# A change to a kernel

A Trainium2 kernel in raw Bass. Each change is traced through the code before it is run; then its result is given, and at the end why.

## The inputs

From the reference program:

~~~python
D_MODEL = 1024
BATCH = 1
SEQ = 512
DEPTH = 1
DEC_BATCH = 8
DEC_SEQ = 1
PAST_LEN = 2048
PAGE_SIZE = 128
MLA_HEADS = 16
Q_LORA = 384
KV_LORA = 256
NOPE_DIM = 64
ROPE_DIM = 32
V_DIM = 64
ROPE_THETA = 10000.0
Q_BLOCK = 128
SM_SCALE = 1.0 / math.sqrt(NOPE_DIM + ROPE_DIM)
SSM_EXPAND = 2
D_INNER = SSM_EXPAND * D_MODEL
SSM_HEAD_DIM = 64
SSM_HEADS = D_INNER // SSM_HEAD_DIM
SSM_GROUPS = 8
HEADS_PER_GROUP = SSM_HEADS // SSM_GROUPS
D_STATE = 128
CONV_W = 4
CONV_DIM = D_INNER + 2 * SSM_GROUPS * D_STATE
SSD_CHUNK = 128
D_FF = 4 * D_MODEL
EPS = 1e-6
IN_SPLITS = (Q_LORA, KV_LORA, ROPE_DIM, D_INNER, CONV_DIM, SSM_HEADS, D_MODEL, D_MODEL)
D_IN_PROJ = sum(IN_SPLITS)
kernel_name = "hybrid_mla_ssd_gated_decode_step"
~~~

The reference program's inputs, by name, type and shape:

~~~text
x_prompt: float32 [1, 512, 1024]
x_sample: float32 [8, 1, 1024]
cache_kv_latent: float32 [1, 160, 128, 256]
cache_k_rope: float32 [1, 160, 128, 32]
state_ssm: float32 [1, 8, 32, 64, 128]
state_conv: float32 [1, 8, 3, 4096]
page_table: int32 [8, 16]
w_in: float32 [1, 1024, 8896]
g_pre_mix: float32 [1, 1024]
g_q: float32 [1, 384]
w_uq: float32 [1, 384, 16, 96]
g_kv: float32 [1, 256]
w_uk: float32 [1, 256, 16, 64]
w_uv: float32 [1, 256, 16, 64]
w_conv: float32 [1, 4, 4096]
b_conv: float32 [1, 4096]
dt_bias: float32 [1, 32]
a_log: float32 [1, 32]
d_skip: float32 [1, 32]
g_ssm: float32 [1, 2048]
w_br_attn: float32 [1, 1024, 1024]
w_br_ssm: float32 [1, 2048, 1024]
w_out: float32 [1, 1024, 1024]
g_post_mix: float32 [1, 1024]
g_pre_mlp: float32 [1, 1024]
w_up: float32 [1, 1024, 4096]
w_down: float32 [1, 4096, 1024]
g_post_mlp: float32 [1, 1024]
~~~

## The kernel

This version passes the check below. Parts that the changes do not touch are left out, as marked.

~~~python
import numpy as np
import concourse.bass as bass
from concourse import mybir
from contextlib import ExitStack
F32 = mybir.dt.float32
F32R = mybir.dt.float32r
I32 = mybir.dt.int32
ALU = mybir.AluOpType
ACT = mybir.ActivationFunctionType
AX = mybir.AxisListType
P = 128
D_MODEL, SEQ, NB = 1024, 512, 8
T = SEQ + NB
HALF = T // 2
PAST, PAGE = 2048, 128
HEADS, Q_LORA, KV_LORA, NOPE, ROPE, V_DIM = 16, 384, 256, 64, 32, 64
D_INNER, SSM_HEADS, GROUPS, STATE, CONV_W = 2048, 32, 8, 128, 4
HPG = SSM_HEADS // GROUPS
CONV_DIM = D_INNER + 2 * GROUPS * STATE
D_FF = 4096
EPS = 1e-6
SM_SCALE = 1.0 / float(np.sqrt(NOPE + ROPE))
NEG = -1e30
CHUNK = 128
NCH = SEQ // CHUNK
KT = D_MODEL // P
TOKT = 65
N_PHYS = 160
PAGES = PAST // PAGE
KPAGE = KV_LORA + ROPE
RAWW = 3 + SEQ + 4 * NB
CONVW = RAWW - 3
# ... lines 33 to 46 stand in the diff
LIN_D = LIN_C + len(FIRST_LIN) + 7 * len(STEADY_LIN) + len(LAST_LIN)
LIN_OV = LIN_D + NB * len(ROW_LIN)
LIN_E = LIN_OV + 1
LIN_F = LIN_E + KT
LIN_N = LIN_F + KT
# ... lines 52 to 60 left out
class Place:
    def __init__(self, index, slot, turn):
        self.index, self.slot, self.turn = index, slot, turn
    def next(self):
        return Place(self.index + 1, 1 - self.slot, self.turn + self.slot)
def fixed(n):
    return Place(n, n % 2, n // 2)
# ... lines 68 to 76 left out
def c_lin(i, name):
    return c_place(LIN_C, FIRST_LIN, STEADY_LIN, LAST_LIN, i, name)
def c_chunk(i, name):
    return c_place(CH_C, FIRST_CH, STEADY_CH, LAST_CH, i, name)
# ... lines 81 to 83 left out
    def link(self, ins):
        self.local += 1
        ins.then_inc(self.sem, 1)
        self.eng.wait_ge(self.sem, self.i * self.per + (self.base + self.local))
# ... lines 88 to 91 left out
        assert self.local == self.per, f"links per iteration: {self.local}, stated {self.per}"
        self.base += trips * self.per
        self.local, self.i, self.per = 0, 0, 0
SMALL = {}
# ... lines 96 to 102 stand in the diff
    pt_done pt_ready pv_done o_ready a_row a_seg a_ecs a_exp y_done state_ready state_out
    yg_ready sqg_ready g_stat g_diag g_val g_hi g_ready z_tanh groups_over
    oa_hi oa_ready pg_k0 pg_k1 pg_r qb_ready sc_done s_bias s_exp  ga_tanh gb_tanh
    bias_row top_row m_row m_col s_own s_mix p_tr p_row o_lat o_row o_sum o_done olat_hi_s olat_ready ov_hi ov_ready mg_val mg_hi mg_ready
    x_sum mix_sum x2_sum acc_sum mix_sq x_again n_stat n_diag x2_val x2_sq h_val h_hi h_ready relu_a f_hi f_ready acc_sq y_val y_out""".split()
def _lay_small():
    at = 0
    for name, n in (("gpre", 8), ("gq", 3), ("gkv", 2), ("gssm", 16), ("gpost", 8), ("gpremlp", 8),
                    ("gpostmlp", 8), ("dskip", 16), ("dtbias", 1), ("alog", 1), ("conv", 8 * 4 * 5)):
# ... lines 112 to 115 left out
def build_layer(nc, d, o):
    ctx = ExitStack()
    with ctx:
# ... lines 119 to 122 left out
        w_stage = sb("w_stage", [P, 2, 1024])
# ... lines 124 to 127 left out
        mid_hi = sb("mid_hi", [P, KT, T], F32R)
        mid_lo = sb("mid_lo", [P, KT, T], F32R)
# ... lines 130 to 136 left out
        ident = sb("ident", [P, P])
# ... lines 138 to 141 left out
        ones = sb("ones", [P, P])
        rows = sb("rows", [P, 2, NCH, SSM_HEADS])
        cs3 = sb("cs3", [SSM_HEADS, SEQ + 16])
# ... lines 145 to 150 left out
        ckv_s = sb("ckv_s", [P, 2, NB])
# ... lines 152 to 155 left out
        diag_flat = sb("diag", [P, T])
# ... lines 157 to 160 left out
        ahead = sb("ahead", [SSM_HEADS, 1])
# ... lines 162 to 169 left out
        sq = part(KT * T, "p (k t) -> p k t", k=KT)
        lat = part(5 * T, "p (k t) -> p k t", k=5)
        dtw = part(5 * T, "p (k t) -> p k t", k=5)
        at[0] = 0
        raw = part(4 * RAWW, "p (k t) -> p k t", k=4)
        Kt = part(2 * T, "p (h t) -> p h t", h=2)
# ... lines 176 to 181 left out
        state = part(256)
# ... lines 183 to 192 left out
        V = part(512, "p (c v) -> p c v", c=NCH)
        Pq = part(1024, "p (u s) -> p u s", u=2)
        PT = part(512)
        sS = part(2048, "p (t b n) -> p t b n", t=2, b=NB)
# ... lines 197 to 221 left out
        lin = ctx.enter_context(nc.psum_tensor("lin", [P, 2, 2, 512], F32))
        Pb = ctx.enter_context(nc.psum_tensor("Pb", [P, 4, 512], F32))
        def small_of(name, k=0):
            a, _ = SMALL[name]
            return small[:, bass.ds(k + a, 1)] if not isinstance(k, int) else small[:, a + k:a + k + 1]
# ... lines 227 to 234 left out
        def spread(ap2, n):
            p_, a_ = ap2.shape
            return ap2.rearrange("p (a o) -> p a o", o=1).to_broadcast([p_, a_, n])
        def repeat(ap2, n):
            p_, a_ = ap2.shape
            return ap2.rearrange("p (o a) -> p o a", o=1).to_broadcast([p_, n, a_])
        S = {n: sem(n) for n in SEMAPHORES}
        block = ctx.enter_context(nc.Block())
        @block.sync
        def _(sp):
# ... lines 245 to 260 left out
            for dst, name in ((small, "small"), (ident, "ident"), (ropet, "ropet"), (amask, "amask"),
                              (smask, "smask")):
                sp.dma_start(dst[:, :], d[name]).then_inc(S["consts_in"], 16)
# ... lines 264 to 281 left out
            sp.wait_ge(S["xc_ready"], 4 * GROUPS)
            sp.wait_ge(S["conv_out"], 16 * GROUPS)
# ... lines 284 to 287 left out
            for n in ("st_out0", "st_out1", "state_out"):
                sp.wait_ge(S[n], 16 * GROUPS)
            sp.wait_ge(S["kpe_out"], 16)
# ... lines 291 to 314 left out
        def _(pool):
            def split(first, last):
                for i in range(0, (last - first) // 2):
                    for j in range(2):
                        slot = (first + j) % 2
                        pool.wait_ge(S["w_hi_done"], i * 2 + (first + j + 1))
# ... lines 321 to 336 left out
        def _(pe):
# ... lines 338 to 343 left out
            def linear(pl, ch, offs, rhs, opens=True, between=None, rhs_ready=None, at_turn=None):
# ... lines 345 to 348 left out
                def passes(k, of):
                    off, (rh, rl) = offs[k], rhs[k]
                    for w, r, p in of:
                        r = (rh, rl)[r]
                        for hf in range(2):
                            mm = pe.matmul(lin[:, pl.slot, hf, 0:HALF], w[:, ch.slot, off:off + P],
# ... lines 355 to 369 left out
                for k in range(n):
                    mm = passes(k, ((w_lo, 0, 2),))
                mm.then_inc(S["lin_done"], 1)
# ... lines 373 to 376 left out
            def statistics(out, src, n):
                for c in range(8):
                    for k in range(n):
                        mm = pe.matmul(out[:, c:c + 1], src[:, k, TOKT * c:TOKT * (c + 1)], ones[:, 0:1],
                                       start=(k == 0), stop=(k == n - 1))
                return mm
            def broadcast_stat(pl):
                free_slot(pl)
                for hf in range(2):
                    mm = pe.matmul(lin[:, pl.slot, hf, 0:HALF], ones[0:TOKT, :], diag[0:TOKT, 4 * hf:4 * hf + 4, :],
                                   start=True, stop=True)
                mm.then_inc(S["lin_done"], 1)
            K8 = [k * P for k in range(KT)]
            pe.wait_ge(S["ones_set"], 1)
            pe.wait_ge(S["consts_in"], 16 * 5)
            pe.wait_ge(S["x_sum"], 1)
            statistics(Pb[0:TOKT, 2, 0:8], sq, 2).then_inc(S["stat_done"], 1)
            pe.wait_ge(S["rstd_diag"], 1)
# ... lines 395 to 415 stand in the diff
                g = i - 1
                def project(name, between=None):
                    if has_in:
                        linear(c_lin(i, name), c_chunk(i, name), K8, act_rhs(), between=between)
                def queries(h):
                    linear(c_lin(i, f"uq{h}"), c_chunk(i, "UQ"), [k * 256 + h * P for k in range(3)],
                           mid_rhs(0, 3), opens=(h == 0))
                def keys():
                    linear(c_lin(i, "uk"), c_chunk(i, "UKV"), [0, P], mid_rhs(3, 2))
                def value_rows():
                    ch, pl = c_chunk(i, "UKV"), c_lin(i, "uv")
                    free_slot(pl)
                    for c in range(NCH):
                        for k in range(2):
# ... lines 430 to 433 left out
                            for n, (x, w) in enumerate(((a, wh), (a, wl), (b, wh))):
                                mm = pe.matmul(lin[:, pl.slot, 0, c * P:(c + 1) * P], x, w,
                                               start=(k == 0 and n == 0), stop=(k == 1 and n == 2))
                    mm.then_inc(S["lin_done"], 1)
                def latent_queries():
                    ch, pl = c_chunk(i, "UKV"), c_lin(i, "ql")
                    free_slot(pl)
                    pe.wait_ge(S["lin_free"], c_lin(i, "uq1").index + 1)
                    for k in range(2):
                        out = lin[:, pl.slot, 0, 16 * k:16 * k + 16]
                        for n, (w, r) in enumerate(((w_hi, qbd_hi), (w_hi, qbd_lo), (w_lo, qbd_hi))):
                            mm = pe.matmul(out, w[:, ch.slot, 256 + k * P:384 + k * P], r[:, :],
# ... lines 446 to 461 stand in the diff
                    keys()
                    value_rows()
                    latent_queries()
                    return
                def scores(u):
# ... lines 467 to 469 left out
                    pe.matmul(Pb[:, pb, 0:(q + 1) * P], Qt[:, h, q * P:(q + 1) * P], Kt[:, h, 0:(q + 1) * P],
                              start=True, stop=False)
                    pe.matmul(Pb[:, pb, q * P:(q + 1) * P], ident[:, :], amask[:, :],
                              start=False, stop=True).then_inc(S["scores"], 1)
                def transposes(u):
                    q, pb = u % 4, u % 2
                    pe.wait_ge(S["prob_ready"], g * 8 + (u + 1))
                    for j in range(q + 1):
                        tr = pe.transpose(Pb[:, 2, j * P:(j + 1) * P], Pq[:, pb, j * P:(j + 1) * P], ident[:, :])
                    tr.then_inc(S["pt_done"], 1)
                def values(u):
                    h, q, pb = u // 4, u % 4, u % 2
                    pe.wait_ge(S["pt_ready"], g * 8 + (u + 1))
                    for j in range(q + 1):
                        mm = pe.matmul(Pb[64 * h:64 * h + 64, pb, 0:P], V[:, j, 64 * h:64 * h + 64],
                                       PT[:, j * P:(j + 1) * P], start=(j == 0), stop=(j == q))
                    mm.then_inc(S["pv_done"], 1)
# ... lines 487 to 498 left out
                def scan_back(c):
                    pe.wait_ge(S["lin_free"], c_lin(i, f"sA{c}").index + 1)
# ... lines 501 to 509 left out
                if g == 0:
                    pe.wait_ge(S["rows_ready"], 1)
                    pe.wait_ge(S["sdec_ready"], 1)
                pe.wait_ge(S["xc_ready"], g * 4 + 4)
                def on_all(name, k):
                    pl = c_lin(i, name)
                    free_slot(pl)
                    for b in range(NB):
                        mm = pe.matmul(lin[:, pl.slot, b // 4, (b % 4) * P:(b % 4 + 1) * P],
                                       xc[:, k, SAMP0 + 4 * b:SAMP0 + 4 * b + 1].to_broadcast([P, P]), ident[:, :],
                                       start=True, stop=True)
                    mm.then_inc(S["lin_done"], 1)
                on_all("bB", 2)
                pe.wait_ge(S["q_ready"], g * 2 + 2)
                pe.wait_ge(S["lin_free"], c_lin(i - 1, "uv").index + 1)
# ... lines 525 to 542 left out
                def group_statistics():
                    pe.wait_ge(S["o_ready"], g * 8 + 8)
                    pe.wait_ge(S["sqg_ready"], g * 2 + 2)
                    statistics(Pb[0:TOKT, 2, 0:8], sqg, 2).then_inc(S["g_stat"], 1)
# ... lines 547 to 569 left out
            def row_scores(b):
# ... lines 571 to 585 left out
                for q in range(4):
                    rows_q = slice(32 * q, 32 * q + 32)
                    for n in range(4):
                        mm = pe.matmul(Pb[32 * n:32 * n + 32, bank, :].rearrange("p (i t) -> p i t", i=4)[:, :, rows_q],
                                       qpb[:, q, :], kT[bank][:, 4 * n:4 * n + 4, 256:KPAGE],
                                       start=False, stop=(q == 3))
                mm.then_inc(S["sc_done"], 1)
# ... lines 593 to 596 left out
            def row_spread(b):
# ... lines 598 to 601 left out
                for i in range(4):
                    tr = pe.transpose(Pb[:, 2, i * P:(i + 1) * P], Pexp[:, i * P:(i + 1) * P], ident[:, :])
                tr.then_inc(S["p_tr"], 1)
            def row_values(b):
# ... lines 606 to 609 left out
                for i in range(4):
                    for n in range(4):
                        mm = pe.matmul(Pb[32 * n:32 * n + 32, 3, 0:256], PTs[:, i, 32 * n:32 * n + 32],
                                       kr[:, 4 * n + i, :], start=(i == 0), stop=(i == 3))
                mm.then_inc(S["o_lat"], 1)
            def row_merge(b):
# ... lines 616 to 621 left out
                for k in range(2):
                    mm = pe.matmul(Pb[:, 3, 256 + 16 * k:272 + 16 * k], ol_sb[:, k * P:(k + 1) * P], mix_w,
                                   start=True, stop=True)
                mm.then_inc(S["o_sum"], 1)
# ... lines 626 to 636 left out
            for pr in range(8):
# ... lines 638 to 640 left out
                for k in range(2):
# ... lines 642 to 644 left out
                    for n, (w, r) in enumerate(((w_hi, view[0]), (w_hi, view[1]), (w_lo, view[0]))):
                        mm = pe.matmul(lin[:, pl.slot, 0, 16 * pr:16 * pr + 16], w[:, ch.slot, off:off + P], r,
# ... lines 647 to 649 left out
            mm.then_inc(S["lin_done"], 1)
# ... lines 651 to 660 left out
            statistics(Pb[0:TOKT, 0, 0:8], sqsum, 1).then_inc(S["n_stat"], 1)
# ... lines 662 to 664 left out
            statistics(Pb[0:TOKT, 0, 8:16], sqsum, 1).then_inc(S["n_stat"], 1)
# ... lines 666 to 686 left out
            statistics(Pb[0:TOKT, 0, 0:8], sqsum, 1).then_inc(S["n_stat"], 1)
# ... lines 688 to 690 left out
        def _(act):
# ... lines 692 to 694 left out
            def round_chunk(ch):
                act.wait_ge(S[f"w_loaded{ch.slot}"], ch.turn * 16 + 16)
                if not (isinstance(ch.index, int) and ch.index < 2):
                    act.wait_ge(S["w_used"], ch.index - 1)
                act.activation(w_hi[:, ch.slot, :], w_stage[:, ch.slot, :], ACT.Copy).then_inc(S["w_hi_done"], 1)
            for k in range(4):
                act.wait_ge(S[f"x_in{k}"], 16)
                act.activation(sq[:, 2 * k:2 * k + 2, :], x_sb[:, 2 * k:2 * k + 2, :], ACT.Square
                               ).then_inc(S["sq_x"], 1)
            act.wait_ge(S["consts_in"], 16 * 5)
            act.activation(ahead[:, :], small_of("alog")[0:32, :], ACT.Exp).then_inc(S["exp_alog"], 1)
            round_chunk(fixed(0))
# ... lines 707 to 712 stand in the diff
                           bias=small_of("dtbias")[0:32, :]).then_inc(S["dt_raw"], 1)
            for k in range(5):
                round_chunk(fixed(2 + k))
                done(fixed(2 + k))
                act.activation(cols(sq[:, k, :]), lin_cols(fixed(2 + k)), ACT.Square).then_inc(S["lat_sq"], 1)
                if k == 0:
                    act.wait_ge(S["dt_raw"], 1)
# ... lines 720 to 748 stand in the diff
                    if between:
                        between()
                    if has_in:
                        pl = c_lin(i, IN_LIN[k])
                        done(pl)
                        act.activation(raw[:, k, 3:3 + HALF], lin[:, pl.slot, 0, 0:HALF], ACT.Copy)
                        act.activation(raw[:, k, 3 + HALF:3 + SEQ], lin[:, pl.slot, 1, 0:SEQ - HALF], ACT.Copy
                                       ).then_inc(S["raw_act"], 1)
                def z_evac(k):
# ... lines 758 to 773 stand in the diff
                    pl = c_lin(i, f"uq{h}")
                    done(pl)
                    act.activation(cols(Qt[0:64, h, :]), lin_cols(pl, 0, 64), ACT.Copy)
                    act.activation(qbd_hi[64 * h:64 * h + 64, 8 * h:8 * h + 8],
                                   lin[0:64, pl.slot, 1, HALF - NB:HALF], ACT.Copy).then_inc(S["qbd_hi_s"], 1)
                def keys_out():
                    pl = c_lin(i, "uk")
                    done(pl)
                    act.activation(cols(Kt[0:64, 0, :]), lin_cols(pl, 0, 64), ACT.Copy).then_inc(S["k_act"], 1)
                    pl = c_lin(i, "uv")
                    done(pl)
# ... lines 785 to 806 stand in the diff
                    act.wait_ge(S["max_bias"], g * 8 + (u + 1))
                    act.activation(Pq[:, pb, 0:(q + 1) * P], Pb[:, pb, 0:(q + 1) * P], ACT.Exp,
                                   bias=sm[:, 2 + pb:3 + pb], scale=SM_SCALE, accum_out=sm[:, 4 + pb:5 + pb]
                                   ).then_inc(S["exp_done"], 1)
                if has_in:
                    history()
                raw_evac(0)
                exponent(0)
                def weights_out(u):
                    q = u % 4
                    act.wait_ge(S["pt_done"], g * 8 + (u + 1))
                    act.activation(PT[:, 0:(q + 1) * P], Pb[:, 2, 0:(q + 1) * P], ACT.Copy).then_inc(S["pt_ready"], 1)
                def output_out(u):
                    h, q, pb = u // 4, u % 4, u % 2
                    act.wait_ge(S["pv_done"], g * 8 + (u + 1))
                    act.activation(at_g(o_attn[64 * h:64 * h + 64], g)[:, q * P:(q + 1) * P],
                                   Pb[64 * h:64 * h + 64, pb, 0:P], ACT.Copy).then_inc(S["o_ready"], 1)
                for c in range(NCH):
# ... lines 825 to 829 left out
                    act.activation(Brow[:, :], lin[:, pl.slot, 1, 256:384], ACT.Copy).then_inc(S["a_row"], 1)
                    exponent(u + 1)
                    act.wait_ge(S["a_seg"], g * 4 + (c + 1))
                    act.activation(ecs[:, :, :], lin[:, pl.slot, 0, :].rearrange("p (h l) -> p h l", h=HPG),
                                   ACT.Exp).then_inc(S["a_ecs"], 1)
# ... lines 835 to 851 left out
                    if c == 0:
                        for t in range(2):
                            act.wait_ge(S["st_new"], g * 2 + (t + 1))
                            act.dma_start(o["stateT"][:, g * 4 + 2 * t:g * 4 + 2 * t + 2, :, :].rearrange(
                                "b h p n -> (h p) b n"), sS[:, t]).then_inc(S[f"st_out{t}"], 16)
# ... lines 857 to 865 left out
                act.dma_start(o["ssmT"][g], state[:, :]).then_inc(S["state_out"], 16)
# ... lines 867 to 872 left out
                for t in range(2):
                    act.wait_ge(S["g_val"], g * 2 + (t + 1))
                    act.activation(mid_hi[:, 5 + t, :], yT[:, t, :], ACT.Copy).then_inc(S["g_hi"], 1)
# ... lines 876 to 896 left out
            for k in range(KT):
                act.wait_ge(S["lin_done"], LIN_D)
                act.activation(mid_hi[:, k, 0:SEQ], o_attn[:, k, :], ACT.Copy).then_inc(S["oa_hi"], 1)
            act.wait_ge(S["groups_over"], 3)
            for n in ("st_out0", "st_out1", "state_out", "conv_out"):
                act.wait_ge(S[n], 16 * GROUPS)
            act.wait_ge(S["kpe_out"], 16)
# ... lines 904 to 906 left out
            def row(b, last):
# ... lines 908 to 914 left out
                act.activation(sms[:, 4:5], lin[:, pl_of("SN").slot, 1, P:P + 1], ACT.Exp, bias=sms[:, 2:3],
                               scale=-SM_SCALE).then_inc(S["s_mix"], 1)
                act.wait_ge(S["bias_row"], b + 1)
                act.activation(srow[0:1, 192:224], srow[0:1, 160:192], ACT.Exp, scale=SM_SCALE).then_inc(S["s_own"], 1)
# ... lines 919 to 925 left out
                if not last:
                    act.wait_ge(S["o_lat"], b + 1)
                    act.sem_inc(S["act_gate"], 1)
                    load_rows(b + 1, 8, PAGES)
                done(pl_of("gb"))
                act.activation(cols(tg[:, :]), lin_cols(pl_of("gb")), ACT.Tanh, scale=0.5).then_inc(S["gb_tanh"], 1)
# ... lines 932 to 940 left out
            for h in range(2):
                src = lin[64 * h:64 * h + 64, LIN_OV % 2, 0, 0:128].rearrange("p (k b h) -> p k b h", k=8, h=2)
                act.activation(mid_hi[64 * h:64 * h + 64, :, SEQ:T], src[:, :, :, h], ACT.Copy).then_inc(S["ov_hi"], 1)
            for i in range(0, KT // 2):
                for j in range(2):
                    round_chunk(looped(CH_E, 2, i, j + 1))
                    act.wait_ge(S["mg_val"], i * 2 + (j + 1))
                    act.activation(at_g(act_hi, i * 2 + j), etmp[:, j, :], ACT.Copy).then_inc(S["mg_hi"], 1)
# ... lines 949 to 957 left out
            for k in range(KT):
                act.wait_ge(S["h_val"], k + 1)
                act.activation(act_hi[:, k, :], mix[:, k, :], ACT.Copy).then_inc(S["h_hi"], 1)
# ... lines 961 to 987 left out
        def _(dve):
# ... lines 989 to 992 left out
            def inverse_rms(src, mean_scale, signal):
                ms, y, t = st[0:TOKT, 0, :], st[0:TOKT, 1, :], st[0:TOKT, 2, :]
                link(dve.tensor_scalar(ms, src, mean_scale, EPS, ALU.mult, ALU.add))
                link(dve.tensor_single_scalar(y.bitcast(I32), ms.bitcast(I32), 1, ALU.logical_shift_right))
                link(dve.tensor_scalar(y.bitcast(I32), y.bitcast(I32), -1.0, float(0x5f3759df), ALU.mult, ALU.add))
                for _ in range(3):
                    link(dve.tensor_tensor(t, y, y, ALU.mult))
                    link(dve.scalar_tensor_tensor(t, t, -0.5, ms, ALU.mult, ALU.mult))
                    link(dve.scalar_tensor_tensor(y, t, 1.5, y, ALU.add, ALU.mult))
                dve.tensor_tensor(diag[0:TOKT], repeat(ident[0:TOKT, 0:TOKT], 8), spread(y, TOKT), ALU.mult
                                  ).then_inc(signal, 1)
            def normed(n, src, gain, pl, val, hi_of, lo_of, s_val, s_hi, s_ready, base):
                done(pl)
                def low(k):
                    dve.wait_ge(s_hi, base + k + 1)
                    dve.tensor_tensor(lo_of(k), val(k), hi_of(k).bitcast(F32), ALU.subtract).then_inc(s_ready, 1)
                for k in range(n):
                    dve.scalar_tensor_tensor(cols(val(k)), cols(src(k)), gain(k), lin_cols(pl), ALU.mult, ALU.mult
                                             ).then_inc(s_val, 1)
                    if k:
                        low(k - 1)
                low(n - 1)
                dve.nop().then_inc(S["lin_free"], 1)
            dve.memset(ones[:, :], 1.0).then_inc(S["ones_set"], 1)
# ... lines 1017 to 1021 left out
            dve.wait_ge(S["consts_in"], 16 * 5)
# ... lines 1023 to 1025 left out
            dve.wait_ge(S["exp_alog"], 1)
            link(dve.tensor_scalar(ahead[:, :], ahead[:, :], -1.0, None, ALU.mult))
            for k in range(1, 4):
                dve.wait_ge(S["sq_x"], k + 1)
# ... lines 1030 to 1033 left out
            dve.wait_ge(S["stat_done"], 1)
# ... lines 1035 to 1038 left out
            def softplus():
                dve.wait_ge(S["sp_ln"], 1)
                x_, e_, u_, l_, m_ = [dtw[0:32, k, :] for k in range(5)]
                link(dve.tensor_scalar(u_, e_, 1.0, -1.0, ALU.add, ALU.add))
                link(dve.tensor_scalar(m_, u_, 0.0, None, ALU.is_equal))
                link(dve.tensor_tensor(u_, u_, m_, ALU.add))
                link(dve.tensor_tensor(l_, l_, m_, ALU.add))
                link(dve.reciprocal(u_, u_))
                link(dve.tensor_tensor(l_, l_, u_, ALU.mult))
                link(dve.tensor_tensor(l_, l_, e_, ALU.mult))
                link(dve.scalar_tensor_tensor(x_, x_, 0.0, l_, ALU.max, ALU.add))
                link(dve.tensor_scalar(u_[:, 0:SEQ], x_[:, 0:SEQ], ahead[:, :], None, ALU.mult))
                dve.memset(m_[:, 0:CHUNK], 1.0)
                link(dve.tensor_copy(cs3[:, SEQ:SEQ + NB], x_[:, SEQ:T]))
                for c in range(NCH):
                    last = dve.tensor_tensor_scan(cs3[:, CHUNK * c:CHUNK * (c + 1)], m_[:, 0:CHUNK],
                                                  u_[:, CHUNK * c:CHUNK * (c + 1)], 0.0, ALU.mult, ALU.add)
                last.then_inc(S["cs_ready"], 1)
            done(fixed(1))
            link(dve.tensor_tensor(cols(x_sb[64:96, 7, :]), lin_cols(fixed(1), 96, 128), cols(ropet[96:128, :]), ALU.mult))
            link(dve.tensor_tensor(cols(Kt[64:96, 0, :]), lin_cols(fixed(1), 64, 96), cols(ropet[64:96, :]), ALU.mult))
            link(dve.tensor_tensor(Kt[64:96, 0, :], Kt[64:96, 0, :], x_sb[64:96, 7, :], ALU.add))
            dve.tensor_copy(Kt[64:96, 1, :], Kt[64:96, 0, :])
            for h in range(2):
                dve.tensor_copy(Kt[96:128, h, :], Kt[64:96, 0, :])
            dve.wait_ge(S["dt_raw"], 1)
            dve.tensor_copy(kpe_s[64:96, :], Kt[64:96, 0, SEQ:T]).then_inc(S["lin_free"], 1)
            for k in range(5):
# ... lines 1067 to 1093 stand in the diff
                g = i - 1
                def raw_samples(k):
                    if has_in:
                        pl = c_lin(i, IN_LIN[k])
                        done(pl)
                        if k == 0:
                            dve.wait_ge(S["hist_in"], i * 16 + 16)
                        dve.wait_ge(S["raw_act"], i * 4 + (k + 1))
                        dve.tensor_copy(raw[:, k, SAMP0 + 3:RAWW:4], lin[:, pl.slot, 1, HALF - NB:HALF]
                                        ).then_inc(S["lin_free"], 1)
                def z_gate(k):
                    dve.wait_ge(S["z_tanh"], i * 2 + (k + 1))
# ... lines 1106 to 1112 stand in the diff
                    dve.wait_ge(S["lin_free"], c_lin(i, IN_LIN[k]).index + 1)
                    if has_rest:
                        dve.wait_ge(S["xc_ready"], i * 4)
                    link(dve.tensor_scalar(a, raw[:, k, 0:CONVW], tap(0), tap(4), ALU.mult, ALU.add))
                    link(dve.scalar_tensor_tensor(a, raw[:, k, 1:1 + CONVW], tap(1), a, ALU.mult, ALU.add))
# ... lines 1118 to 1125 stand in the diff
                    pl = c_lin(i, f"uq{h}")
                    done(pl)
                    link(dve.tensor_tensor(cols(Qt[64:128, h, :]), lin_cols(pl, 64, 128), cols(ropet[64:128, :]), ALU.mult))
                    dve.wait_ge(S["qbd_hi_s"], i * 2 + (h + 1))
                    dve.tensor_tensor(qbd_lo[64 * h:64 * h + 64, 8 * h:8 * h + 8],
                                      lin[0:64, pl.slot, 1, HALF - NB:HALF],
                                      qbd_hi[64 * h:64 * h + 64, 8 * h:8 * h + 8].bitcast(F32), ALU.subtract
                                      ).then_inc(S["lin_free"], 1)
                    link(dve.tensor_copy(rtmp[64:96, 0:NB], Qt[96:128, h, SEQ:T]))
                    dve.tensor_tensor(qpe_s[64:96, :, i * 2 + h], Qt[64:96, h, SEQ:T], rtmp[64:96, 0:NB], ALU.add
                                      ).then_inc(S["q_ready"], 1)
                def scaled_state(t):
                    dve.wait_ge(S[f"st_in{t}"], i * 16 + 16)
                    dve.tensor_tensor(sS[:, t], sS[:, t], spread(sdec_all[:, i, t, 8:16], STATE), ALU.mult)
                def keys_out():
                    pl = c_lin(i, "uk")
                    done(pl)
                    dve.wait_ge(S["k_act"], i + 1)
                    dve.tensor_copy(cols(Kt[0:64, 1, :]), lin_cols(pl, 64, 128)).then_inc(S["lin_free"], 1)
                    pl = c_lin(i, "uv")
# ... lines 1146 to 1149 left out
                def latents_out():
                    pl = c_lin(i, "ql")
                    done(pl)
                    for k in range(2):
                        cp = dve.tensor_copy(qlat[:, k, :, bass.ds(i * 2, 2)],
# ... lines 1155 to 1179 stand in the diff
                    q, pb = u % 4, u % 2
                    dve.wait_ge(S["scores"], g * 8 + (u + 1))
                    link(dve.reduce_max(sm[:, pb:pb + 1], Pb[:, pb, 0:(q + 1) * P], AX.X))
                    dve.tensor_scalar(sm[:, 2 + pb:3 + pb], sm[:, pb:pb + 1], -SM_SCALE, None, ALU.mult
# ... lines 1184 to 1190 left out
                def scan_front(c):
                    pl = c_lin(i, f"sA{c}")
# ... lines 1193 to 1195 left out
                    dve.tensor_tensor(seg[:, :, :], lin[:, pl.slot, 0, :].rearrange("p (h l) -> p h l", h=HPG),
                                      repeat(smask[:, :], HPG), ALU.min).then_inc(S["a_seg"], 1)
# ... lines 1198 to 1209 left out
                def scan_back(c):
# ... lines 1211 to 1215 left out
                    if c == 0:
                        dve.tensor_copy(state[:, :], Pb[:, 3, 256:512]).then_inc(S["state_ready"], 1)
# ... lines 1218 to 1229 left out
                dve.wait_ge(S["xc_ready"], g * 4 + 4)
# ... lines 1231 to 1234 left out
                for t in range(2):
                    link(dve.tensor_tensor(sT[:, :, :], bB, spread(dtx[:, t, :], STATE), ALU.mult))
                    dve.tensor_tensor(sS[:, t], sS[:, t], sT[:, :, :], ALU.add).then_inc(S["st_new"], 1)
# ... lines 1238 to 1241 left out
                def sample_y(t):
                    pl = c_lin(i, "bC")
                    if t == 0:
                        dve.wait_ge(S["xc_ready"], i * 4)
# ... lines 1246 to 1469 left out
def weight_stream(w_in, w_uq, w_uk, w_uv, w_br_attn, w_br_ssm, w_out, w_up, w_down):
# ... lines 1471 to 1496 left out
    def group_rest(name, g):
# ... lines 1498 to 1501 left out
        elif name == "UKV":
            uk = w_uk[:, 2 * g:2 * g + 2, :].reshape(KV_LORA, P)
            uv = w_uv[:, 2 * g:2 * g + 2, :].reshape(KV_LORA, P)
# ... lines 1505 to 1536 left out
def lay_out(x):
# ... lines 1538 to 1543 left out
    conv = np.concatenate([a["w_conv"][0], a["b_conv"][0][None]], axis=0).T
# ... lines 1545 to 1579 left out
    hist = np.zeros((GROUPS, P, 4, NB, 4), np.float32)
# ... lines 1581 to 1584 left out
def give_back(r, chan):
# ... lines 1586 to 1588 left out
    conv = np.zeros((CONV_DIM, RAWW - SEQ), np.float32)
    conv[chan.reshape(-1)] = r["convT"].transpose(0, 2, 1, 3).reshape(-1, RAWW - SEQ)
    rows = conv[:, 3:].reshape(CONV_DIM, NB, 4)[:, :, 1:4]
# ... lines 1592 to 1609 left out
~~~

## The check

Each version is built for the chip and then run in the instruction-level simulator with its race detector on. The run must end, and the outputs must be finite and agree with the reference within bounds. A version can fail by a data race, a semaphore race, a deadlock, NaN or inf, wrong values, a read of memory that it has not written, or a refusal by the build. The simulator fills memory that was never written with NaN and refuses most reads of bytes that still belong to an earlier tile.

## Change 1, to the kernel above

~~~diff
--- before.py
+++ after.py
@@ -33,14 +33,15 @@
 SAMP0 = SEQ + 3
 IN_LIN = ["x0", "x1", "b", "c", "z0", "z1"]
 S_LIN = [f"s{m}" for m in range(8)]
-FIRST_LIN = IN_LIN + ["uq0", "uq1", "uk", "uv", "ql"]
+FIRST_LIN = ["x0", "x1", "bcq", "b", "c", "bckv", "z0", "z1", "uq0", "uq1", "uk", "uv", "ql"]
+FIRST_CONV = [3, 0, 1, 2]
 STEADY_LIN = (["bB", "x0", "sA0", "x1", "bC", "sA1", "b", "sA2", "c", "sA3", "z0", "z1", "uq0", "bc", "uq1", "uk", "uv", "ql"]
               + S_LIN)
 LAST_LIN = ["bB", "sA0", "bC", "sA1", "sA2", "sA3", "bc"] + S_LIN
 FIRST_CH = IN_LIN + ["UQ", "UKV"]
 STEADY_CH = IN_LIN + ["UQ", "UKV", "SA", "SB"]
 LAST_CH = ["SA", "SB"]
-PRE_LIN = ["bcx", "misc", "q0", "q1", "q2", "kv0", "kv1", "bcq", "bckv"]
+PRE_LIN = ["bcx", "misc", "q0", "q1", "q2", "kv0", "kv1"]
 PRE_CH = ["misc", "q0", "q1", "q2", "kv0", "kv1"]
 ROW_LIN = ["SN", "ga", "gb"]
 LIN_C = len(PRE_LIN)
@@ -96,7 +97,7 @@
 ARENA = 18836
 DMA_SCRATCH = 1024
 SEMAPHORES = """w_loaded0 w_loaded1 w_split w_used w_hi_done dve_chain act_chain lin_done lin_free
-    x_in0 x_in1 x_in2 x_in3 consts_in ones_set pe_gate sp_gate act_gate exp_alog sq_x stat_done rstd_diag norm_val norm_hi act_ready
+    sdec_rhs x_in0 x_in1 x_in2 x_in3 consts_in ones_set pe_gate sp_gate act_gate exp_alog sq_x stat_done rstd_diag norm_val norm_hi act_ready
     dt_raw kpe_ready lat_sq sp_ln cs_ready rows_tr rows_ready kv_val kv_out kpe_out arena_free
     hist_in conv_out raw_act conv_acc conv_tanh xc_ready qbd_hi_s q_ready k_act v_act
     sdec_mm sdec_ready st_in0 st_in1 st_new st_out0 st_out1 scores max_bias exp_done prob_ready
@@ -395,21 +396,19 @@
             broadcast_stat(fixed(0))
             for k in range(6):
                 linear(fixed(1 + k), fixed(k), K8, act_rhs(), rhs_ready=(S["act_ready"], 0) if k == 0 else None)
-            pe.wait_ge(S["cs_ready"], 1)
-            for c in range(NCH):
-                pe.transpose(Pb[:, 3, 32 * c:32 * c + 32], cs3[:, CHUNK * c:CHUNK * (c + 1)], ident[0:32, 0:32])
-            for c in range(NCH):
-                tr = pe.transpose(Pb[:, 3, 128 + 32 * c:160 + 32 * c], dtw[0:32, 0, CHUNK * c:CHUNK * (c + 1)],
-                                  ident[0:32, 0:32])
-            tr.then_inc(S["rows_tr"], 1)
-            pe.wait_ge(S["lat_sq"], 3)
-            statistics(Pb[0:TOKT, 2, 8:16], sq[:, 0:3, :], 3).then_inc(S["stat_done"], 1)
-            pe.wait_ge(S["lat_sq"], 5)
-            statistics(Pb[0:TOKT, 0, 0:8], sq[:, 3:5, :], 2).then_inc(S["stat_done"], 1)
-            pe.wait_ge(S["rstd_diag"], 2)
-            broadcast_stat(fixed(7))
-            pe.wait_ge(S["rstd_diag"], 3)
-            broadcast_stat(fixed(8))
+            def scan_rows():
+                pe.wait_ge(S["cs_ready"], 1)
+                for c in range(NCH):
+                    pe.transpose(Pb[:, 3, 32 * c:32 * c + 32], cs3[:, CHUNK * c:CHUNK * (c + 1)], ident[0:32, 0:32])
+                for c in range(NCH):
+                    tr = pe.transpose(Pb[:, 3, 128 + 32 * c:160 + 32 * c], dtw[0:32, 0, CHUNK * c:CHUNK * (c + 1)],
+                                      ident[0:32, 0:32])
+                tr.then_inc(S["rows_tr"], 1)
+            def latent_statistics():
+                pe.wait_ge(S["lat_sq"], 3)
+                statistics(Pb[0:TOKT, 2, 8:16], sq[:, 0:3, :], 3).then_inc(S["stat_done"], 1)
+                pe.wait_ge(S["lat_sq"], 5)
+                statistics(Pb[0:TOKT, 0, 0:8], sq[:, 3:5, :], 2).then_inc(S["stat_done"], 1)
             def group(i):
                 has_in = not (isinstance(i, int) and i == GROUPS)
                 has_rest = not (isinstance(i, int) and i == 0)
@@ -446,16 +445,21 @@
                                            start=(n == 0), stop=(n == 2))
                     mm.then_inc(S["lin_done"], 1)
                 if not has_rest:
-                    for name in IN_LIN:
-                        project(name)
-                    pe.wait_ge(S["cs_ready"], 1)
-                    pe.wait_ge(S["sp_ln"], 2)
-                    for f in range(GROUPS):
-                        for h in range(HPG):
-                            mm = pe.matmul(Pb[:, 1, 64 * f + 16 * h:64 * f + 16 * h + 16],
-                                           ident[0:32, 4 * f + h:4 * f + h + 1].to_broadcast([32, P]),
-                                           cs3[:, SEQ:SEQ + 16], start=True, stop=True)
-                    mm.then_inc(S["sdec_mm"], 1)
+                    project("x0")
+                    latent_statistics()
+                    project("x1")
+                    scan_rows()
+                    pe.wait_ge(S["rstd_diag"], 2)
+                    broadcast_stat(c_lin(0, "bcq"))
+                    project("b")
+                    project("c")
+                    pe.wait_ge(S["rstd_diag"], 3)
+                    broadcast_stat(c_lin(0, "bckv"))
+                    project("z0")
+                    project("z1")
+                    pe.wait_ge(S["sdec_rhs"], 1)
+                    pe.matmul(Pb[:, 1, :], ones[0:32, :], diag_flat[0:32, 0:SSM_HEADS * 16], start=True, stop=True
+                              ).then_inc(S["sdec_mm"], 1)
                     pe.wait_ge(S["act_ready"], KT + 5)
                     queries(0)
                     queries(1)
@@ -707,6 +711,10 @@
             for k in range(KT):
                 act.wait_ge(S["norm_val"], k + 1)
                 act.activation(act_hi[:, k, :], sq[:, k, :], ACT.Copy).then_inc(S["norm_hi"], 1)
+            act.dma_start(raw[:, :, SAMP0:RAWW], d["hist"][0]).then_inc(S["hist_in"], 16)
+            for t in range(2):
+                act.dma_start(sS[:, t], d["state"][:, 2 * t:2 * t + 2, :, :].rearrange("b h p n -> (h p) b n")
+                              ).then_inc(S[f"st_in{t}"], 16)
             round_chunk(fixed(1))
             done(fixed(1))
             act.activation(cols(dtw[0:32, 0, :]), lin_cols(fixed(1), 0, 32), ACT.Identity,
@@ -720,29 +728,20 @@
                     chain.link(act.activation(dtw[0:32, 1, :], dtw[0:32, 0, :], ACT.Abs))
                     chain.link(act.activation(dtw[0:32, 1, :], dtw[0:32, 1, :], ACT.Exp, scale=-1.0))
                     act.activation(dtw[0:32, 3, :], dtw[0:32, 1, :], ACT.Ln, bias=1.0).then_inc(S["sp_ln"], 1)
-            for k in range(5):
-                act.wait_ge(S["norm_val"], KT + k + 1)
-                act.activation(mid_hi[:, k, :], sq[:, k, :], ACT.Copy).then_inc(S["norm_hi"], 1)
-            act.dma_start(o["kvT"], sq[:, 3:5, :]).then_inc(S["kv_out"], 16)
-            act.dma_start(o["kpeT"], Kt[64:96, 0, :]).then_inc(S["kpe_out"], 16)
-            act.wait_ge(S["cs_ready"], 1)
-            act.activation(cs3[:, SEQ + 8:SEQ + 16], dtw[0:32, 0, SEQ:T], ACT.Exp, scale=ahead[:, :]
-                           ).then_inc(S["sp_ln"], 1)
-            act.wait_ge(S["kv_out"], 16)
-            act.wait_ge(S["rows_ready"], 1)
+            def latents_rounded(first, last):
+                for k in range(first, last):
+                    act.wait_ge(S["norm_val"], KT + k + 1)
+                    act.activation(mid_hi[:, k, :], sq[:, k, :], ACT.Copy).then_inc(S["norm_hi"], 1)
             def group(i):
                 has_in = not (isinstance(i, int) and i == GROUPS)
                 has_rest = not (isinstance(i, int) and i == 0)
                 g = i - 1
                 hist = d["hist"]
                 def history():
-                    if has_rest:
-                        act.wait_ge(S["xc_ready"], i * 4)
-                        act.wait_ge(S["conv_out"], i * 16)
-                        act.dma_start(raw[:, :, SAMP0:RAWW],
-                                      hist[bass.ds(i, 1)].rearrange("a p k c -> p (a k) c")).then_inc(S["hist_in"], 16)
-                    else:
-                        act.dma_start(raw[:, :, SAMP0:RAWW], hist[0]).then_inc(S["hist_in"], 16)
+                    act.wait_ge(S["xc_ready"], i * 4)
+                    act.wait_ge(S["conv_out"], i * 16)
+                    act.dma_start(raw[:, :, SAMP0:RAWW],
+                                  hist[bass.ds(i, 1)].rearrange("a p k c -> p (a k) c")).then_inc(S["hist_in"], 16)
                 def raw_evac(k, between=None):
                     if has_in:
                         round_chunk(c_chunk(i, IN_LIN[k]).next())
@@ -758,16 +757,16 @@
                     pl = c_lin(i, f"z{k}")
                     done(pl)
                     act.activation(cols(sz_of(i, k)), lin_cols(pl), ACT.Tanh, scale=0.5).then_inc(S["z_tanh"], 1)
-                def conv_tanh(k):
-                    act.wait_ge(S["conv_acc"], i * 4 + (k + 1))
+                def conv_tanh(n):
+                    k = n if has_rest else FIRST_CONV[n]
+                    act.wait_ge(S["conv_acc"], i * 4 + (n + 1))
                     act.activation(xc[:, k, :], cacc[:, k, :], ACT.Tanh).then_inc(S["conv_tanh"], 1)
                 def conv_rows_out():
                     act.wait_ge(S["lin_free"], c_lin(i, "c").index + 1)
                     act.dma_start(o["convT"][i], raw[:, :, SEQ:RAWW]).then_inc(S["conv_out"], 16)
                 def state_in():
                     for t in range(2):
-                        if has_rest:
-                            act.wait_ge(S[f"st_out{t}"], i * 16)
+                        act.wait_ge(S[f"st_out{t}"], i * 16)
                         act.dma_start(sS[:, t], d["state"][:, i * 4 + 2 * t:i * 4 + 2 * t + 2, :, :].rearrange(
                             "b h p n -> (h p) b n")).then_inc(S[f"st_in{t}"], 16)
                 def queries_out(h):
@@ -785,22 +784,36 @@
                     act.activation(V[:, 0:2, :], lin[:, pl.slot, 0, 0:256].rearrange("p (c v) -> p c v", c=2), ACT.Copy
                                    ).then_inc(S["v_act"], 1)
                 if not has_rest:
-                    history()
-                    for k in range(4):
-                        raw_evac(k)
-                        if k:
-                            conv_tanh(k - 1)
-                    for k in range(2):
-                        round_chunk(c_chunk(i, f"z{k}").next())
-                        z_evac(k)
+                    raw_evac(0)
+                    act.wait_ge(S["cs_ready"], 1)
+                    act.activation(cs3[:, SEQ + 8:SEQ + 16], dtw[0:32, 0, SEQ:T], ACT.Exp, scale=ahead[:, :]
+                                   ).then_inc(S["sp_ln"], 1)
+                    raw_evac(1)
+                    latents_rounded(0, 3)
+                    raw_evac(2)
+                    raw_evac(3)
+                    latents_rounded(3, 5)
+                    act.dma_start(o["kvT"], sq[:, 3:5, :]).then_inc(S["kv_out"], 16)
+                    act.dma_start(o["kpeT"], Kt[64:96, 0, :]).then_inc(S["kpe_out"], 16)
+                    round_chunk(c_chunk(i, "z0").next())
+                    z_evac(0)
+                    act.wait_ge(S["kv_out"], 16)
+                    conv_tanh(0)
+                    round_chunk(c_chunk(i, "z1").next())
+                    z_evac(1)
+                    conv_tanh(1)
+                    conv_rows_out()
+                    conv_tanh(2)
+                    round_chunk(c_chunk(i, "UKV"))
+                    queries_out(0)
+                    queries_out(1)
                     conv_tanh(3)
-                    conv_rows_out()
-                    state_in()
                     round_chunk(c_chunk(i, "UKV"))
                     queries_out(0)
                     queries_out(1)
                     round_chunk(c_chunk(i, "UKV").next())
                     keys_out()
+                    act.wait_ge(S["rows_ready"], 1)
                     return
                 def exponent(u):
                     q, pb = u % 4, u % 2
@@ -1067,27 +1080,25 @@
                 done(fixed(2 + k))
                 dve.wait_ge(S["lat_sq"], k + 1)
                 dve.tensor_copy(cols(lat[:, k, :]), lin_cols(fixed(2 + k))).then_inc(S["lin_free"], 1)
-                if k == 1:
-                    softplus()
-            dve.wait_ge(S["stat_done"], 2)
-            inverse_rms(Pb[0:TOKT, 2, 8:16], 1.0 / Q_LORA, S["rstd_diag"])
-            normed(3, lambda k: lat[:, k, :], lambda k: small_of("gq", k), fixed(7), lambda k: sq[:, k, :],
-                   lambda k: mid_hi[:, k, :], lambda k: mid_lo[:, k, :],
-                   S["norm_val"], S["norm_hi"], S["act_ready"], KT)
-            dve.wait_ge(S["stat_done"], 3)
-            inverse_rms(Pb[0:TOKT, 0, 0:8], 1.0 / KV_LORA, S["rstd_diag"])
-            normed(2, lambda k: lat[:, 3 + k, :], lambda k: small_of("gkv", k), fixed(8), lambda k: sq[:, 3 + k, :],
-                   lambda k: mid_hi[:, 3 + k, :], lambda k: mid_lo[:, 3 + k, :],
-                   S["norm_val"], S["norm_hi"], S["act_ready"], KT + 3)
-            dve.tensor_copy(ckv_s[:, :, :], sq[:, 3:5, SEQ:T])
-            dve.wait_ge(S["rows_tr"], 1)
-            dve.tensor_scalar(rows[:, 0, :, :].rearrange("p c h -> p (c h)"), Pb[:, 3, 0:128], -1.0, None, ALU.mult)
-            dve.tensor_copy(rows[:, 1, :, :].rearrange("p c h -> p (c h)"), Pb[:, 3, 128:256]
-                            ).then_inc(S["rows_ready"], 1)
-            dve.wait_ge(S["sp_ln"], 2)
-            dve.wait_ge(S["rows_ready"], 1)
-            dve.wait_ge(S["norm_hi"], KT + 5)
-            link(dve.memset(raw[:, :, 0:3], 0.0))
+            softplus()
+            def query_latents():
+                normed(3, lambda k: lat[:, k, :], lambda k: small_of("gq", k), c_lin(0, "bcq"), lambda k: sq[:, k, :],
+                       lambda k: mid_hi[:, k, :], lambda k: mid_lo[:, k, :],
+                       S["norm_val"], S["norm_hi"], S["act_ready"], KT)
+            def key_latents():
+                normed(2, lambda k: lat[:, 3 + k, :], lambda k: small_of("gkv", k), c_lin(0, "bckv"),
+                       lambda k: sq[:, 3 + k, :], lambda k: mid_hi[:, 3 + k, :], lambda k: mid_lo[:, 3 + k, :],
+                       S["norm_val"], S["norm_hi"], S["act_ready"], KT + 3)
+                dve.tensor_copy(ckv_s[:, :, :], sq[:, 3:5, SEQ:T])
+            def scan_rows():
+                dve.wait_ge(S["rows_tr"], 1)
+                dve.tensor_scalar(rows[:, 0, :, :].rearrange("p c h -> p (c h)"), Pb[:, 3, 0:128], -1.0, None, ALU.mult)
+                dve.tensor_copy(rows[:, 1, :, :].rearrange("p c h -> p (c h)"), Pb[:, 3, 128:256]
+                                ).then_inc(S["rows_ready"], 1)
+                dve.wait_ge(S["sp_ln"], 2)
+                dve.tensor_tensor(diag_flat[0:32, 0:SSM_HEADS * 16].rearrange("p (h c) -> p h c", c=16),
+                                  spread(ident[0:32, 0:32], 16), repeat(cs3[:, SEQ:SEQ + 16], SSM_HEADS), ALU.mult
+                                  ).then_inc(S["sdec_rhs"], 1)
             def group(i):
                 has_in = not (isinstance(i, int) and i == GROUPS)
                 has_rest = not (isinstance(i, int) and i == 0)
@@ -1106,7 +1117,8 @@
                     pl = c_lin(i, f"z{k}")
                     dve.scalar_tensor_tensor(cols(sz_of(i, k)), cols(sz_of(i, k)), 1.0, lin_cols(pl),
                                              ALU.add, ALU.mult).then_inc(S["lin_free"], 1)
-                def conv(k):
+                def conv(n):
+                    k = n if has_rest else FIRST_CONV[n]
                     def tap(n):
                         return small_of("conv", i * 20 + (5 * k + n))
                     a = cacc[:, k, :]
@@ -1118,8 +1130,9 @@
                     link(dve.scalar_tensor_tensor(a, raw[:, k, 2:2 + CONVW], tap(2), a, ALU.mult, ALU.add))
                     dve.scalar_tensor_tensor(a, raw[:, k, 3:3 + CONVW], tap(3), a, ALU.mult, ALU.add
                                              ).then_inc(S["conv_acc"], 1)
-                def silu(k):
-                    dve.wait_ge(S["conv_tanh"], i * 4 + (k + 1))
+                def silu(n):
+                    k = n if has_rest else FIRST_CONV[n]
+                    dve.wait_ge(S["conv_tanh"], i * 4 + (n + 1))
                     dve.scalar_tensor_tensor(xc[:, k, :], xc[:, k, :], 1.0, cacc[:, k, :], ALU.add, ALU.mult
                                              ).then_inc(S["xc_ready"], 1)
                 def queries_out(h):
@@ -1155,25 +1168,40 @@
                                              lin[:, pl.slot, 0, 16 * k:16 * k + 16].rearrange("p (h b) -> p b h", h=2))
                     cp.then_inc(S["lin_free"], 1)
                 if not has_rest:
-                    for k in range(4):
-                        raw_samples(k)
-                        if k:
-                            silu(k - 1)
-                        conv(k)
+                    link(dve.memset(raw[:, :, 0:3], 0.0))
+                    raw_samples(0)
+                    dve.wait_ge(S["stat_done"], 2)
+                    inverse_rms(Pb[0:TOKT, 2, 8:16], 1.0 / Q_LORA, S["rstd_diag"])
+                    raw_samples(1)
+                    query_latents()
+                    dve.wait_ge(S["stat_done"], 3)
+                    inverse_rms(Pb[0:TOKT, 0, 0:8], 1.0 / KV_LORA, S["rstd_diag"])
+                    raw_samples(2)
+                    raw_samples(3)
+                    key_latents()
+                    scan_rows()
+                    conv(0)
+                    dve.wait_ge(S["kv_out"], 16)
+                    conv(1)
                     z_gate(0)
-                    z_gate(1)
-                    silu(3)
+                    silu(0)
                     dve.wait_ge(S["sdec_mm"], 1)
                     for h in range(2):
                         src = Pb[64 * h:64 * h + 64, 1, :].rearrange("p (f t h c) -> p f t h c", f=GROUPS, t=2, h=2)
                         cp = dve.tensor_copy(sdec_all[64 * h:64 * h + 64, :, :, :], src[:, :, :, h, :])
                     cp.then_inc(S["sdec_ready"], 1)
                     dve.wait_ge(S["sdec_ready"], 1)
+                    conv(2)
+                    z_gate(1)
+                    silu(1)
+                    queries_out(0)
+                    queries_out(1)
+                    conv(3)
+                    silu(2)
                     for t in range(2):
                         scaled_state(t)
-                    queries_out(0)
-                    queries_out(1)
                     keys_out()
+                    silu(3)
                     latents_out()
                     return
                 def row_max(u):
~~~

### Trace

1. Hunks in order.
 - Tables: `FIRST_LIN` gains `bcq` and `bckv`, `PRE_LIN` loses them, and `FIRST_CONV = [3, 0, 1, 2]` is new.
 - Semaphores: `sdec_rhs` is added.
 - PE prologue: the row transposes and latent statistics become functions (Pb banks 3, 2, 0).
 - PE group 0: projections are interleaved with them. The 32 small decay matmuls become one matmul of `ones` by `diag_flat` into Pb bank 1.
 - ACT prologue: the history and state DMAs move up (`raw`, `sS`), and latent rounding becomes a function.
 - ACT helpers: `history` and `state_in` lose their group 0 arms, and `conv_tanh` is remapped.
 - ACT group 0: a new order (`cs3`, `kv_out`, `kpe_out`, `w_hi`, `Qt`, `qbd_hi`, `rows_ready`).
 - DVE prologue: `softplus` follows the latent copies, and the rest becomes functions. `scan_rows` now writes `diag_flat`.
 - DVE helpers: `conv` and `silu` are remapped through `FIRST_CONV`.
 - DVE group 0: a new order.

2. Indices. `PRE_LIN` now has 7 names, so `LIN_C` is 7. Group 0 has 13 names: x0=7, x1=8, bcq=9, b=10, c=11, bckv=12, z0=13, z1=14, uq0=15, uq1=16, uk=17, uv=18, ql=19. Earlier it was 9+11=20 linears in all, now 7+13=20, so the steady base is unchanged. PE order is x0, x1, bcq, b, c, bckv, z0, z1, which matches. DVE frees in the order x0 (`raw_samples(0)`), x1, bcq (the nop in `normed`), b, c, bckv, z0, z1, uq0, uq1. That also matches.

3. Does the new early part deadlock? PE `latent_statistics` needs `lat_sq` 5, which ACT gives in its prologue. DVE's `inverse_rms` needs `stat_done` 2 and 3 from it. `scan_rows` on PE needs `cs_ready`, which DVE's `softplus()` gives before the group. ACT then raises `sp_ln` to 2 after `cs_ready`. The `bcq` broadcast needs `rstd_diag` 2, signalled before `raw_samples(1)`. `query_latents` needs ACT's `latents_rounded(0, 3)`, which follows `raw_evac(1)`, and that needs only x1. The same shape holds for `bckv`: `raw_samples(3)` needs `raw_act` 4, and then `latents_rounded(3, 5)` runs. No cycle appears.

4. Is `diag` rewritten while PE still reads it? The second `inverse_rms` follows `done(bcq)` inside `normed`. The decay operand is written after `done(bckv)`. Both overwrites are behind the reader's completion.

5. Decay matmul. The right side is [32, 512] out of 520 columns of `diag_flat`. Column 16h+c holds `cs3[h, SEQ+c]` on partition h only, so a ones contraction gives that value on all 128 partitions. The old column 64f+16h is 16(4f+h), the same layout. 512 fp32 fill exactly one PSUM bank, the limit of one matmul. `dve.wait_ge(S["sp_ln"], 2)` covers the last 8 columns. `cs_ready` is incremented by the last scan on the same engine, and ACT waited for it before `sp_ln` 2, so the read of the first 8 columns, copied before the scans, is covered too.

6. Remapped conv. Inside `conv(n)`, `tap(n)` shadows n, but its body uses the outer k. Counts still rise one per call. `conv(0)` works on channel block 3 and waits for c to be freed, which `raw_samples(3)` has done.

7. Early DMAs into `raw` and `sS`. Do they share arena bytes with `sq`, `lat` or `dtw`? `at[0] = 0` restarts the allocator, but the starting offset of `sq` is in left-out lines 162 to 169. If `sq` began at 0, Kt at 2188 would overlap `sq[:, 4]`, which ACT squares into after DVE writes Kt in the passing code, so `sq` probably begins elsewhere. This stays undecided.

8. ACT late part of group 0, read as it results from the diff:
 `conv_tanh(2)`, `round_chunk(c_chunk(i, "UKV"))`, `queries_out(0)`, `queries_out(1)`, `conv_tanh(3)`, then again `round_chunk(c_chunk(i, "UKV"))`, `queries_out(0)`, `queries_out(1)`, then `.next()` and `keys_out()`.
 The added three lines stand before `conv_tanh(3)`, and the unchanged three stand after it. Does the hunk header agree? The new side is 3 context, 24 added, 6 context and 3 context lines, 36 in all, as stated. The pair is really executed twice.

9. Is the first set needed? DVE runs `queries_out(0)` and `queries_out(1)` before `conv(3)`, waiting for `qbd_hi_s` 1 and 2. `conv_tanh(3)` needs `conv_acc` 4. So the first set lets `conv(3)` proceed, and there is no deadlock there. The second set is surplus.

10. Does the second set block? UKV is chunk 6+7=13, slot 1, turn 6. It waits for `w_loaded1` 112 and `w_used` 12, both already met. `queries_out` only does `done(pl)`, so `lin_done` 16 and 17 have long been reached. Nothing holds it.

11. What does the second `queries_out(0)` touch? It reads `lin` slot 1 (index 15) again. DVE incremented `lin_free` for uq0 before `conv(3)`, so PE may write uk (17) into the same slot and banks. uk needs chunk 13, already rounded by the first call, and then split by Pool. So PE's uk matmuls and ACT's second read of uq0 have nothing between them. ACT waits only for a count reached before, and PE waits only for `lin_free`, already given. uq1 against uv (18) in slot 0 is similar. On PSUM this is a PE write against an ACT read in one bank and quadrant, which the Trainium skill's PSUM page names as a collision that the hardware does not arbitrate.

12. The second `round_chunk` rewrites `w_hi[:, 1, :]` while Pool's split and PE's `keys()` read it as the UKV weights. The only guard is `w_used` 12, which says chunk 11 is used, not chunk 13. It is a second unordered pair. It also rereads `w_stage[:, 1]`, where a later load may land; the load's wait is left out.

13. Further: the second `queries_out` calls write `qbd_hi` again. `w_hi_done` and `qbd_hi_s` then run ahead by 1 and 2. Pool's wait for chunk 14, `w_hi_done` 15, is met by the surplus increment before ACT has rounded chunk 14. That is another race, met later. All these increments come from ACT itself, so they meet the waits too early rather than hanging them.

14. Weighing. The moved broadcasts, decay matmul and conv order close, and the arena overlay stays open. The surplus second set on ACT is certain on every schedule: it reads `lin` and writes `w_hi` with no wait against PE or Pool. Values might even be rewritten unchanged, but the accesses are unordered, and the race detector should report them before any later wrong value or NaN. The forecast is a data race in group 0 around `w_hi` slot 1 or the `lin` slots of uq0 and uq1.

Verdict before the run: it fails with a data race (chance of passing: 3 in 100).

### Result

The version failed with a data race.

~~~text
RaceCondition: Single-core race (core 0)
READ(w_stage) without proper synchronization with prior op WRITE(w_stage) that updates w_loaded1 to 128, but this READ only waited on w_loaded1 >= 112. The prior op is SDMA packets on HWDGE queue of SP (qSPDynamicHW) engines 0,1,2,3,4,5,6,7,8,9,10,11,12,13,14,15 (#24 on engine 0).
Prior Instruction I-90 :  SP DMACopy wait:S[w_split]>=14 out=[dt.float32@w_stage_set+1024:[[2048, 128], [1, 1024]]] in=[dt.float32@in_wall_set+1966080:[[1024, 128], [1, 1024]]] queue=qSPDynamicHW mode=Copy oob_is_err=True cce_op=AluOpType.bypass single_packet=False ant_dge_precooked=True  update:S[w_loaded1]+=16
Current Instruction I-14619 : ACT Activation wait:S[w_used]>=12 out=[dt.float32r@w_hi_set+1024:[[2048, 128], [1, 1024]]] in=[dt.float32@w_stage_set+1024:[[2048, 128], [1, 1024]], 0, 1, 0] func=ActivationFunctionType.Copy  update:S[w_hi_done]++1
~~~

## Trying a fix

Step 12 found it: the surplus `round_chunk(c_chunk(i, "UKV"))` rereads `w_stage` slot 1 at `w_loaded1` 112, while SP, let through by `w_split` 14, loads chunk 15 there, to 128. DVE needs the first set before `conv(3)`, so the set after `conv_tanh(3)` must go.

~~~diff
--- before.py
+++ after.py
@@ -809,7 +809,4 @@
                     queries_out(1)
                     conv_tanh(3)
-                    round_chunk(c_chunk(i, "UKV"))
-                    queries_out(0)
-                    queries_out(1)
                     round_chunk(c_chunk(i, "UKV").next())
                     keys_out()
~~~

ACT now rounds chunks 7 to 14 once each in group 0, and `qbd_hi_s` ends at 2, so no wait is met early. `conv_tanh(3)` follows both query evacuations, and DVE reaches `conv(3)` after them, so no cycle appears. `keys_out` still follows the rounding of chunk 14. The remaining risk is the arena overlay: early writes to `raw` and `sS`, or `cacc` and `xc` over latents, might race at places that rest on left-out offsets. Chance of passing: 88 in 100.

The patched version passed the check.

The run confirms that the early DMAs into `raw` and `sS` and the new group 0 order pass once the second set is gone; the patched version was not run on a chip. The patch cures the fault: each reread and surplus increment goes, while `conv_tanh(3)` keeps its place. It takes back nothing of the new order that the change set up. The forecast guessed at left-out offsets for the arena risk, and no race appeared there.

## Why change 1 failed

The rule behind the message: a read and a load of one buffer must be ordered; here that means either the read after the load, through the load's full count, or the load after the read, through something that the load waits for. In the passing kernel the same `round_chunk` line ran once, and the load's `w_split` wait, fed through `w_hi_done`, stood behind its read. With the line run twice, the first call's `w_hi_done` lets Pool split chunk 13 and so opens the load's wait, and nothing holds the load behind the second read. The Pool lines that raise `w_split` are left out, so that link is inferred from its name and from the wait in the message.

A chip would likely be harmed (not run). By the code, chunk 15's bytes can reach `w_hi` slot 1 while UKV weights are in use, and the surplus `w_hi_done` releases Pool's split of chunk 14 early. The Trainium skill's PSUM page also makes a TensorE write against a ScalarE read of one bank and quadrant an error with wrong data.

The trace in hindsight. Step 8 decided it by noticing the doubled lines and recounting the hunk as 36. Step 12 reached the reported buffer: "a later load may land". It rested on the left-out load wait, which the message now prints.

Step 14 places the race "around `w_hi` slot 1 or the `lin` slots", while the reported pair is on `w_stage`. The run stopped at that pair, so the others were not confirmed singly; the patched version lacks them, as it lacks step 13's surplus increments.

Step 7 rested on left-out offsets. The patched version keeps the early DMAs, so the simulator accepts them there.

To carry over. When a change reorders an engine's calls, list the resulting sequence and count each call. A repeated call that waits on an absolute semaphore value passes at once, and it may touch a slot that its own first increment has already let others refill.
